# Two-branch gated attention layer with rotary embedding, sinks and layer norm

A Trainium2 kernel in raw Bass, and a series of changes to it. Each change is traced through the code, then its result is given.

The kernel streams weights through a four-slot ring, splits each block into high and low float32r parts, and forms every projection as three matmuls per pair into four PSUM accumulators. Branch A attends over blocks of 128 queries with a sink per head, and branch B combines three key groups; the gated outputs of both are then merged, projected and normalised. The attention of one iteration is interleaved with the projection matmuls of the next by `A_PLAN` and `B_PLAN`, which assign the stages `scores`, `turn_probs`, `values` and `turn_out` to block numbers. Scores sit in `ps_scores` (two banks), transposed probabilities in `ps_turn` (branch B puts two of its six blocks in `ps_scores`), and outputs in `ps_out`. Handovers between engines are ordered by counting semaphores such as `scores_ready`, `negmax_ready`, `probs_ready`, `probsT_ready` or `outT_used`, raised once per unit.

## The inputs

The reference program's inputs, by name, type and shape:

~~~text
x: float32 [1, 512, 2048]
positions: int32 [1, 512]
w_in: float32 [1, 2048, 11520]
b_gate: float32 [1, 2, 2048]
sinks: float32 [1, 16]
w_pa: float32 [1, 1024, 2048]
w_pb: float32 [1, 512, 2048]
w_out: float32 [1, 2048, 2048]
ln_g: float32 [1, 2048]
ln_b: float32 [1, 2048]
~~~

## The kernel

This version passes the check below. Parts that the changes do not touch are left out, as marked.

~~~python
from contextlib import ExitStack
import concourse.bass as bass
from concourse import mybir
F32 = mybir.dt.float32
F32R = mybir.dt.float32r
I32 = mybir.dt.int32
ALU = mybir.AluOpType
ACT = mybir.ActivationFunctionType
P = 128
SEQ = 512
D = 2048
NR = 4
KT = D // P
A_HEADS, A_KV, A_DH = 16, 2, 64
B_GROUPS, B_HEADS, B_DH = 3, 4, 128
A_WIDTH = A_HEADS * A_DH
KV_WIDTH = A_KV * A_DH
GW = B_HEADS * B_DH
QA = 0
KA = QA + A_WIDTH
GA = KA + 2 * KV_WIDTH
QB = GA + A_WIDTH
KB = QB + B_GROUPS * GW
VB = KB + B_GROUPS * GW
GB = VB + B_GROUPS * GW
MG = GB + GW
ALPHA = 2.0 ** 0.25
EPS = 1e-5
A_SCALE = A_DH ** -0.5
B_SCALE = B_DH ** -0.5
MASKED = -1.0e30
RING = 4
LOADS = 4
SLOT = 1024
PRO_JOBS = 12
A_ITERS, A_JOBS, A_UNITS = 4, 8, 8
B_JOBS, B_UNITS = 24, 4
M_ITERS, M_JOBS = 8, 12
O_ITERS, O_JOBS = 4, 8
AHEAD = 2
def job_a(i): return i * A_JOBS + PRO_JOBS
def job_b(h): return h * B_JOBS + (PRO_JOBS + A_ITERS * A_JOBS)
def job_m(n): return n * M_JOBS + (PRO_JOBS + A_ITERS * A_JOBS + B_HEADS * B_JOBS)
def job_o(n): return n * O_JOBS + (PRO_JOBS + A_ITERS * A_JOBS + B_HEADS * B_JOBS + M_ITERS * M_JOBS)
def fills_a(bank, i): return i + (1 if bank < 2 else 0)
def fills_b(bank, h): return h * (3 if bank < 3 else 2) + fills_a(bank, A_ITERS)
def fills_m(bank, n): return n * 2 + fills_b(bank, B_HEADS)
def fills_o(bank, n): return n + fills_m(bank, M_ITERS)
def unit_a(i): return i * A_UNITS
def unit_b(h): return h * B_UNITS + A_ITERS * A_UNITS
def stages(units, every, t, v, o):
    plan = {}
    for name, late in (("turn_out", o), ("values", v), ("turn_probs", t), ("scores", 0)):
        for u in range(units):
            plan.setdefault(u * every + late, []).append((name, u))
    return plan
A_PLAN = stages(A_UNITS, 3, 3, 5, 7)
B_PLAN = stages(B_UNITS, 6, 3, 5, 7)
B_PLAN_MERGE = stages(B_UNITS, 3, 2, 3, 4)
def groups(spec):
    job = 0
    for g, (jobs, banks) in enumerate(spec):
        for q in range(jobs):
            for bank in banks:
                yield job + q, g, q, bank, q == 0, q == jobs - 1
        job += jobs
A_BLOCKS = list(groups([(8, (0, 1, 2, 3))]))
B_BLOCKS = list(groups([(8, (0, 1, 2)), (8, (0, 1, 2, 3)), (8, (0, 1, 2, 3))]))
M_BLOCKS = list(groups([(4, (0, 1)), (4, (2, 3)), (2, (0, 1)), (2, (2, 3))]))
O_BLOCKS = list(groups([(8, (0, 1, 2, 3))]))
def build(nc, xT, x, pos, w_in, gate_bias, sinks, w_pa, w_pb, w_out, ln_g, ln_b, rope_rows, mask_a_in, mask_b_in, out):
    with ExitStack() as ctx:
        base = (nc.sbuf_base + 63) // 64 * 64
        fence = ctx.enter_context(nc.sbuf_tensor("arena", [P, (nc.sbuf_usable_end - base - 64) // 4], F32))
        del fence
        top = [base]
        def at(name, offset, shape, dt=F32):
            return nc.alloc_sbuf_tensor_at(name, shape, dt, offset=offset)
        def sb(name, shape, dt=F32):
            n = 4
            for s in shape[1:]:
                n *= s
            where, top[0] = top[0], top[0] + (n + 31) // 32 * 32
            assert top[0] <= nc.sbuf_usable_end
            return at(name, where, shape, dt)
        def sem(name):
            return ctx.enter_context(nc.semaphore(name))
        x_hi, x_lo = sb("x_hi", [P, KT, SEQ], F32R), sb("x_lo", [P, KT, SEQ], F32R)
        raw = sb("raw", [P, RING, SLOT])
        w_hi, w_lo = sb("w_hi", [P, RING, SLOT], F32R), sb("w_lo", [P, RING, SLOT], F32R)
        og_at = top[0]
        og_hi, og_lo = sb("og_hi", [P, 12, SEQ], F32R), sb("og_lo", [P, 12, SEQ], F32R)
        z = at("z", og_at, [P, NR, D])
        g_row, b_row = at("g_row", og_at + 4 * NR * D, [P, D]), at("b_row", og_at + 4 * (NR + 1) * D, [P, D])
        shared_at = top[0]
        q_b, k_b = sb("q_b", [P, B_GROUPS, SEQ]), sb("k_b", [P, B_GROUPS, SEQ])
        branch_at = top[0]
        v_b = sb("v_b", [P, NR, B_GROUPS * B_DH])
        mask_b = sb("mask_b", [P, NR * SEQ + 2 * P])
        probs_b = sb("probs_b", [P, SEQ + 2 * P])
        gate_b = sb("gate_b", [P, SEQ])
        q_a = at("q_a", branch_at, [P, 2, SEQ])
        gate_a = at("gate_a", branch_at + 4096, [P, 2, SEQ])
        k_a = at("k_a", branch_at + 8192, [P, A_KV, SEQ])
        v_a = at("v_a", branch_at + 12288, [P, 4, P])
        mask_a = at("mask_a", branch_at + 14336, [P, 2 * P])
        probs_a = at("probs_a", branch_at + 15360, [P, 2, 2, 2 * P + 3])
        angle, turns, rest = (at(n, shared_at + 2048 * k, [P, SEQ]) for k, n in enumerate(("angle", "turns", "rest")))
        pos_row = at("pos_row", shared_at + 3 * 2048, [P, SEQ], I32)
        k_rot = at("k_rot", shared_at + 4 * 2048, [P, SEQ])
        vT_a = at("vT_a", shared_at + 5 * 2048, [P, SEQ])
        merged = at("merged", shared_at, [P, KT, SEQ])
        probsT = sb("probsT", [P, 6, P])
        out_q = sb("out_q", [P, P])
        shifted = sb("shifted", [P, SEQ])
        tables_at = top[0]
        cos_a, sin_a, cos_b, sin_b = (sb(n, [P, SEQ]) for n in ("cos_a", "sin_a", "cos_b", "sin_b"))
        part_a, part_b = at("part_a", tables_at, [P, 2, SEQ]), at("part_b", tables_at + 4096, [P, 2, SEQ])
        ident = sb("ident", [P, P])
        rope_col = sb("rope_col", [P, 4])
        gbias = sb("gbias", [P, 2 * KT])
        sink_row = sb("sink_row", [P, A_HEADS])
        sink_pair = sb("sink_pair", [P, A_HEADS, 2])
        rowmax, negmax = sb("rowmax", [P, 2, 2]), sb("negmax", [P, 2, 2])
        denom, rdenom = sb("denom", [P, 2, 2]), sb("rdenom", [P, 2, 2])
        stats = sb("stats", [P, NR, O_ITERS, 6])
        variance, root, correction = sb("variance", [P, NR]), sb("root", [P, NR]), sb("correction", [P, NR])
        meanvar, rstd, shift = sb("meanvar", [P, NR, 2]), sb("rstd", [P, NR]), sb("shift", [P, NR])
        acc = [ctx.enter_context(nc.psum_tensor(f"acc{b}", [P, SEQ], F32)) for b in range(4)]
        ps_scores = ctx.enter_context(nc.psum_tensor("ps_scores", [P, 2 * SEQ], F32))
        ps_turn = ctx.enter_context(nc.psum_tensor("ps_turn", [P, SEQ], F32))
        ps_out = ctx.enter_context(nc.psum_tensor("ps_out", [P, SEQ], F32))
# ... lines 133 to 143 left out
        masked_ready = sem("masked_ready")
        scores_ready, rowmax_ready, negmax_ready = sem("scores_ready"), sem("rowmax_ready"), sem("negmax_ready")
        probs_ready, probsT_psum, probsT_ready = sem("probs_ready"), sem("probsT_psum"), sem("probsT_ready")
        probsT_tail, recip_ready, out_psum = sem("probsT_tail"), sem("recip_ready"), sem("out_psum")
# ... lines 148 to 161 left out
        def by_block(t):
            return t.rearrange("p (b r j) -> p r b j", b=4, r=NR)
        def by_residue(t):
            return t.rearrange("p (r b j) -> p r b j", b=4, r=NR)
        block = ctx.enter_context(nc.Block())
        @block.sync
        def _(sp):
            def job(n, first, off, pieces):
                slot = off % RING
                loads = reversed(list(pieces(raw[:, slot, :])))
                if not first:
                    sp.wait_ge(lo_done, n + (off - RING + 1))
                for dst, src in loads:
                    sp.dma_start(dst, src).then_inc(raw_in[slot], 16)
            def halves(dst, src):
                return [(dst[h:h + P // 2], src[h:h + P // 2]) for h in (0, P // 2)]
            def load_x(m):
                return lambda t: [part for k in range(2)
                                  for part in halves(t[:, SEQ * k:SEQ * k + SEQ], xT_v[:, 2 * m + k, :])]
            def load_kv(m):
                return lambda t: [(t[:, 256 * k:256 * k + 256], w_in_v[:, 4 * m + k, KA:GA]) for k in range(4)]
            def load_a(i, q):
                def pieces(t):
                    for half, col in enumerate((QA, GA)):
                        for k in range(2):
                            c = 512 * half + 256 * k
                            src = w_in_v[:, 2 * q + k, col:col + A_WIDTH].rearrange("p (v c) -> p v c", v=A_KV)
                            yield (t[:, c:c + 256].rearrange("p (v c) -> p v c", v=A_KV), src[:, :, bass.ds(i * P, P)])
                return pieces
            def load_b(h, g, q):
                def pieces(t):
                    col = (QB, KB, VB)[g]
                    for k in range(2):
                        c = (512 if g == 1 else 384) * k
                        src = w_in_v[:, 2 * q + k, col:col + B_GROUPS * GW].rearrange("p (g c) -> p g c", g=B_GROUPS)
                        dst = t[:, c:c + 384].rearrange("p (g c) -> p g c", g=B_GROUPS)
                        if g == 1:
                            yield dst, src[:, :, bass.ds(h * P, P)]
                            yield t[:, c + 384:c + 512], w_in_v[:, 2 * q + k, GB:GB + GW][:, bass.ds(h * P, P)]
                        else:
                            yield from halves(dst, src[:, :, bass.ds(h * P, P)])
                return pieces
            def load_m(n, g, q):
                def pieces(t):
                    cols = bass.ds(n * 256, 256)
                    for k in range(4):
                        if g < 2:
                            yield (t[:, 256 * k:256 * k + 256],
                                   w_in_v[:, 4 * q + k, MG + D * g:MG + D * (g + 1)][:, cols])
                        elif g == 2:
                            yield t[:, 256 * k:256 * k + 256], w_pa_v[:, 4 * q + k, cols]
                        elif k < 2:
                            yield from halves(t[:, 256 * k:256 * k + 256], w_pb_v[:, 2 * q + k, cols])
                return pieces
            def load_o(n, q):
                return lambda t: [part for k in range(2)
                                  for part in halves(t[:, 512 * k:512 * k + 512], w_out_v[:, 2 * q + k, bass.ds(n * 512, 512)])]
# ... lines 219 to 229 left out
            def iter_a(i):
                for q in range(A_JOBS):
                    job(job_a(i), False, q, load_a(i, q))
            def iter_b(h, first):
                for k in range(B_JOBS):
                    job(job_b(h), False, k, load_b(h, k // 8, k % 8))
                    if first and k == 15:
                        sp.wait_ge(og_ready, 2 * A_ITERS)
                        sp.dma_start(mask_b[:], mask_b_in).then_inc(mask_b_in_sem, 16)
            def iter_m(n):
                for k in range(M_JOBS):
                    g, q = ((0, k) if k < 4 else (1, k - 4) if k < 8 else (2, k - 8) if k < 10 else (3, k - 10))
                    job(job_m(n), False, k, load_m(n, g, q))
            def iter_o(n, first):
                for q in range(O_JOBS):
                    job(job_o(n), False, q, load_o(n, q))
                    if first and q == 3:
                        sp.wait_ge(full[3], fills_m(3, M_ITERS))
                        for r in range(NR):
                            sp.dma_start(z[:, r, :], x_v[r]).then_inc(x_in[r], 16)
                        sp.dma_start(g_row[:], ln_g.partition_broadcast(P)).then_inc(row_in, 16)
                        sp.dma_start(b_row[:], ln_b.partition_broadcast(P)).then_inc(row_in, 16)
# ... lines 252 to 271 left out
            def low(dst, slot, hi, n):
                pool.wait_ge(hi_done, n + 1)
                nc.gpsimd.tensor_tensor(dst, raw[:, slot, :], hi.bitcast(F32), ALU.subtract).then_inc(lo_done, 1)
# ... lines 275 to 289 left out
        @block.scalar
        def _(act):
            def high(n, off):
                s = off % RING
                act.wait_ge(raw_in[s], n * (16 * LOADS // RING) + 16 * LOADS * (off // RING + 1))
                act.wait_ge(slot_used, n + (off - 2 * RING - RING + 1))
                nc.scalar.activation(w_hi[:, s, :], raw[:, s, :], ACT.Copy).then_inc(hi_done, 1)
            def exps_a(u, a):
                b, j = divmod(u, 2)
                lo = P if b == 0 else 0
                act.wait_ge(negmax_ready, a + 1)
                for hh in range(2):
                    s = probs_a[:, j, hh, lo:2 * P + 1]
                    e = nc.scalar.activation(s, s, ACT.Exp, bias=negmax[:, j, hh:hh + 1], scale=A_SCALE,
                                             accum_out=denom[:, j, hh:hh + 1])
                e.then_inc(probs_ready, 1)
            def exps_b(u, a):
                act.wait_ge(negmax_ready, a + 1)
                nc.scalar.activation(probs_b[:], probs_b[:], ACT.Exp, bias=negmax[:, u % 2, 0:1], scale=B_SCALE,
                                     accum_out=denom[:, u % 2, 0:1]).then_inc(probs_ready, 1)
            def probs_out(kind, u, a):
                act.wait_ge(probsT_psum, a + 1)
                if kind == "b" or u:
                    act.wait_ge(out_psum, a)
                dst, src = probsT[:, 0:4, :], ps_turn.rearrange("p (c q) -> p c q", c=4)
                if kind == "a" and u < 2:
                    dst, src = (t.rearrange("p (v k) q -> p v k q", v=2)[:, :, 1, :] for t in (dst, src))
                nc.scalar.activation(dst, src, ACT.Copy).then_inc(probsT_ready, 1)
            def attend(kind, plan, g, first_unit):
                for stage, u in plan.get(g, ()):
                    if stage == "scores":
                        (exps_a if kind == "a" else exps_b)(u, first_unit + u)
                    if stage == "turn_probs":
                        probs_out(kind, u, first_unit + u)
            n = 0
            for m in range(4):
                for k in (2 * m, 2 * m + 1, None):
                    act.wait_ge(raw_in[n % RING], 16 * LOADS * (n // RING + 1))
                    dst = w_hi[:, m, :] if k is None else x_hi[:, 2 * k:2 * k + 2, :].rearrange("p k c -> p (k c)")
                    nc.scalar.activation(dst, raw[:, n % RING, :], ACT.Copy).then_inc(hi_done, 1)
                    n += 1
            for k, (table, col) in enumerate(((cos_b, None), (sin_b, 1), (cos_a, None), (sin_a, 3))):
                act.wait_ge(table_arg, k + 1)
                scale = 1.0 if col is None else rope_col[:, col:col + 1]
                nc.scalar.activation(table[:], rest[:], ACT.Sin, scale=scale).then_inc(table_done, 1)
            for off in range(AHEAD):
                high(job_a(0), off)
            act.wait_ge(full[1], 1)
            nc.scalar.activation(by_block(vT_a[:]), by_residue(acc[1][:]), ACT.Copy).then_inc(free[1], 1)
            def iter_a(i, with_attention):
                for g, (job, _, _, bank, _, last) in enumerate(A_BLOCKS):
                    if bank == 0:
                        high(job_a(i), job + AHEAD)
                    if with_attention:
                        attend("a", A_PLAN, g, unit_a(i - 1))
                    if not with_attention and g == 8:
                        act.wait_ge(v_turned, 1)
                        nc.scalar.activation(v_a[:], ps_turn.rearrange("p (b c) -> p b c", b=4), ACT.Copy)\
# ... lines 348 to 370 left out
            def iter_m(n, first, last_iter):
                for g, (job, group, _, bank, _, last) in enumerate(M_BLOCKS):
# ... lines 373 to 376 left out
                    if last and group < 2:
                        act.wait_ge(full[bank], fills_m(bank, n) + 1)
                        if not first and bank % 2 == 0:
                            act.wait_ge(merged_ready, n * 2)
                        part, t = (part_a, part_b)[group], bank % 2
# ... lines 382 to 386 left out
                    if last_iter and group == 2 and job == 9 and bank == 1:
                        merged_high(8, 12, 12)
                        merged_high(12, 14, 14)
            def merged_high(lo, hi, ready):
                act.wait_ge(merged_ready, ready)
                act.wait_ge(full[3], fills_m(3, M_ITERS - 1) + 1)
                nc.scalar.activation(x_hi[:, lo:hi, :], merged[:, lo:hi, :], ACT.Copy).then_inc(merged_hi_ready, 1)
            def iter_o(n, last_iter):
                for g, (job, _, _, bank, _, last) in enumerate(O_BLOCKS):
                    if bank == 0 and not (last_iter and job + AHEAD >= O_JOBS):
                        high(job_o(n), job + AHEAD)
            iter_a(0, False)
# ... lines 399 to 418 left out
        def _(dve):
            step = [0]
            def chain(instruction):
                step[0] += 1
                instruction.then_inc(table_step, 1)
                dve.wait_ge(table_step, step[0])
# ... lines 425 to 430 left out
            def reduce_angle(dst, src, unit, offset):
                chain(nc.vector.tensor_scalar(turns[:], src, 1.0 / (two_pi * unit), offset, ALU.mult, ALU.add))
                chain(nc.vector.tensor_scalar(turns[:], turns[:], magic, -magic, ALU.add, ALU.add))
                for k, c in enumerate((c1, c2, c3)):
                    chain(nc.vector.scalar_tensor_tensor(dst, turns[:], -c * unit, src if k == 0 else dst,
                                                         ALU.mult, ALU.add))
# ... lines 437 to 447 left out
            dve.wait_ge(small_in, 48)
            nc.vector.tensor_scalar(sink_pair[:, :, 0], sink_row[:], 1.0 / A_SCALE, None, ALU.mult).then_inc(sink_step, 1)
            nc.vector.tensor_scalar(sink_pair[:, :, 1], sink_row[:], -1.0, None, ALU.mult).then_inc(sink_step, 1)
            dve.wait_ge(sink_step, 2)
            dve.wait_ge(table_done, 4)
            def rope(dst, bank, filled, done, parts_done, half, cos, sin):
                dve.wait_ge(full[bank], filled)
                dve.wait_ge(rope_done, done)
                to_order, from_order = (by_block, by_residue) if half == 32 else (lambda t: t, lambda t: t)
                nc.vector.tensor_tensor(to_order(dst), from_order(acc[bank][:]), from_order(cos[:]), ALU.mult)\
                    .then_inc(rope_parts, 1)
                parts = P // half
                for k in range(parts):
                    to, frm = slice(half * k, half * (k + 1)), slice(half * (k ^ 1), half * ((k ^ 1) + 1))
                    last = nc.vector.tensor_tensor(to_order(shifted[to, :]), from_order(acc[bank][frm, :]),
                                                   from_order(sin[frm, :]), ALU.mult)
                    last.then_inc(free[bank] if k == parts - 1 else rope_parts, 1)
                dve.wait_ge(rope_parts, parts_done)
                dve.wait_ge(free[bank], filled)
                nc.vector.tensor_tensor(dst, dst, shifted[:], ALU.add).then_inc(rope_done, 1)
            parts_a, parts_b = 4, 2
            def mask_max_a(u, a):
                b, j = divmod(u, 2)
                lo = P if b == 0 else 0
                dve.wait_ge(scores_ready, a + 1)
                if u >= 2:
                    dve.wait_ge(probsT_psum, a - 1)
                nc.vector.tensor_copy(probs_a[:, j, :, 2 * P:2 * P + 1], probs_a[:, j, :, 2 * P + 1:2 * P + 2])
                masked = probs_a[:, j, :, lo:2 * P]
                nc.vector.tensor_tensor(masked, ps_scores[:].rearrange("p (h k) -> p h k", h=2)[:, :, lo:2 * P],
                                        mask_a[:, lo:2 * P].unsqueeze(1).to_broadcast([P, 2, 2 * P - lo]), ALU.add)\
                    .then_inc(masked_ready, 1)
                dve.wait_ge(masked_ready, a + 1)
                nc.vector.tensor_reduce(rowmax[:, j, :], masked, mybir.AxisListType.X, ALU.max).then_inc(rowmax_ready, 1)
                dve.wait_ge(rowmax_ready, a + 1)
                nc.vector.scalar_tensor_tensor(negmax[:, j, :], rowmax[:, j, :], -A_SCALE, probs_a[:, j, :, 2 * P + 2],
                                               ALU.mult, ALU.min).then_inc(negmax_ready, 1)
            def mask_max_b(u, a):
                dve.wait_ge(scores_ready, a + 1)
                dve.wait_ge(probsT_psum, a)
                nc.vector.tensor_tensor(probs_b[:, 0:SEQ], ps_scores[:, 0:SEQ], mask_b[:, u * SEQ:(u + 1) * SEQ], ALU.add)
                nc.vector.tensor_tensor(probs_b[:, SEQ:SEQ + 2 * P], ps_scores[:, SEQ:SEQ + 2 * P],
                                        mask_b[:, NR * SEQ:NR * SEQ + 2 * P], ALU.add).then_inc(masked_ready, 1)
                dve.wait_ge(masked_ready, a + 1)
                nc.vector.tensor_reduce(rowmax[:, u % 2, 0:1], probs_b[:], mybir.AxisListType.X, ALU.max)\
                    .then_inc(rowmax_ready, 1)
                dve.wait_ge(rowmax_ready, a + 1)
                nc.vector.tensor_scalar(negmax[:, u % 2, 0:1], rowmax[:, u % 2, 0:1], -B_SCALE, None, ALU.mult)\
                    .then_inc(negmax_ready, 1)
            def probs_tail(u, a, h):
                dve.wait_ge(probsT_psum, a + 1)
                dve.wait_ge(out_psum, a)
                nc.vector.tensor_copy(probsT[:, 4:6, :], ps_scores[:, SEQ + 2 * P:2 * SEQ].rearrange("p (c q) -> p c q", c=2))\
                    .then_inc(probsT_tail, 1)
            def scale_out(kind, u, a):
                j = u % 2
# ... lines 504 to 508 left out
                if kind == "a":
                    shape = [P, 2, A_DH]
                    nc.vector.tensor_tensor(out_q[:].rearrange("p (h d) -> p h d", h=2),
                                            ps_out[:, 0:P].rearrange("p (h d) -> p h d", h=2),
# ... lines 513 to 517 left out
            def split_gated(kind, gated, tile, done):
                hi, lo = (t[:, bass.ds(tile, 1), :].rearrange("p t s -> p (t s)") for t in (og_hi, og_lo))
                if kind == "a":
                    hi, lo, gated = by_residue(hi), by_residue(lo), by_block(gated)
                nc.vector.tensor_copy(hi, gated).then_inc(og_hi_ready, 1)
                dve.wait_ge(og_hi_ready, done + 1)
                nc.vector.tensor_tensor(lo, gated, hi.bitcast(F32), ALU.subtract).then_inc(og_ready, 1)
            def gate_out(kind, u, a, i):
                dve.wait_ge(outT_psum, a + 1)
                b, j = divmod(u, 2)
                g = gate_a[:, j, b * P:(b + 1) * P] if kind == "a" else gate_b[:, u * P:(u + 1) * P]
                nc.vector.tensor_tensor(g, ps_out[:, P:2 * P], g, ALU.mult).then_inc(outT_used, 1)
                if kind == "a" and b == 3:
                    dve.wait_ge(outT_used, a + 1)
                    split_gated(kind, gate_a[:, j, :], i + A_ITERS * j, i * 2 + j)
                if kind == "b" and u == 3:
                    dve.wait_ge(outT_used, a + 1)
                    split_gated(kind, gate_b[:], i + 2 * A_ITERS, i + 2 * A_ITERS)
            def attend(kind, plan, g, first_unit, i):
                if kind == "a" and g == 0:
                    nc.vector.tensor_copy(probs_a[:, :, :, 2 * P + 1:2 * P + 3].rearrange("p j v c -> p (j v) c"),
                                          sink_pair[:, bass.ds(i * 4, 4), :]).then_inc(sink_set, 1)
                    dve.wait_ge(sink_set, i + 1)
                if kind == "b" and g == 0:
                    dve.wait_ge(mask_b_in_sem, 16)
                for stage, u in plan.get(g, ()):
                    a = first_unit + u
                    if stage == "scores":
                        (mask_max_a if kind == "a" else mask_max_b)(u, a)
                    elif stage == "turn_probs" and kind == "b":
                        probs_tail(u, a, i)
                    elif stage == "values":
                        scale_out(kind, u, a)
                    elif stage == "turn_out":
                        gate_out(kind, u, a, i)
            def gate(dst, src, bank, done):
                dve.wait_ge(sig_ready, done + 1)
                nc.vector.tensor_tensor(dst, src, dst, ALU.mult).then_inc(free[bank], 1)
            rope(k_rot[:], 0, 1, 0, parts_a, 32, cos_a, sin_a)
            dve.wait_ge(rope_done, 1)
            for kv in range(A_KV):
                for hh in range(2):
                    nc.vector.tensor_copy(k_a[A_DH * hh:A_DH * hh + A_DH, kv, :], k_rot[A_DH * kv:A_DH * kv + A_DH, :])\
                        .then_inc(rope_done, 1)
            def iter_a(i, with_attention):
                for g, (job, _, _, bank, _, last) in enumerate(A_BLOCKS):
                    if with_attention:
                        attend("a", A_PLAN, g, unit_a(i - 1), i - 1)
                    if last and bank < 2:
                        if with_attention and bank == 0:
                            dve.wait_ge(scores_ready, unit_a(i))
                        rope(q_a[:, bank, :], bank, fills_a(bank, i) + 1, i * 2 + (5 + bank),
                             i * (2 * parts_a) + parts_a * (bank + 2), 32, cos_a, sin_a)
                    elif last:
                        gate(by_block(gate_a[:, bank - 2, :]), by_residue(acc[bank][:]), bank, i * 2 + (bank - 2))
            all_a = parts_a * (1 + 2 * A_ITERS)
            def iter_b(h, first):
                for g, (job, group, _, bank, _, last) in enumerate(B_BLOCKS):
# ... lines 576 to 579 left out
                    if last and group < 2 and bank < 3:
                        if not first and group == 0 and bank == 0:
                            dve.wait_ge(scores_ready, unit_b(h))
                        tile = h * (6 * parts_b) + (all_a + parts_b * (3 * group + bank + 1))
# ... lines 584 to 587 left out
            def iter_m(n, first):
                for g, (job, group, _, bank, _, last) in enumerate(M_BLOCKS):
# ... lines 590 to 594 left out
                    if last and group >= 2:
# ... lines 596 to 600 left out
                        if group == 3:
                            dve.wait_ge(free[bank], fills_m(bank, n) + 2)
                            dve.wait_ge(free[t], fills_m(t, n) + 2)
                            nc.vector.tensor_tensor(merged[:, bass.ds(n * 2 + t, 1), :].rearrange("p k c -> p (k c)"),
                                                    part_a[:, t, :], part_b[:, t, :], ALU.add).then_inc(merged_ready, 1)
                    if isinstance(n, int) and n == M_ITERS - 1 and group == 3 and job == 10 and bank == 3:
                        for c in range(3):
                            merged_low(4 * c, 4 * c + 4, c + 1)
                        merged_low(12, 14, 4)
            def merged_low(lo, hi, ready):
                dve.wait_ge(merged_hi_ready, ready)
                nc.vector.tensor_tensor(x_lo[:, lo:hi, :], merged[:, lo:hi, :], x_hi[:, lo:hi, :].bitcast(F32),
                                        ALU.subtract).then_inc(merged_lo_ready, 1)
            def iter_o(n, last_iter):
                for r in range(NR):
                    dve.wait_ge(full[r], fills_o(r, n) + 1)
                    if isinstance(n, int) and n == 0:
                        dve.wait_ge(x_in[r], 16)
                    chunk = z[:, r, bass.ds(n * SEQ, SEQ)]
# ... lines 620 to 622 left out
                    nc.vector.bn_stats(stats[:, r, bass.ds(n, 1), :].rearrange("p n s -> p (n s)"), chunk)\
                        .then_inc(stats_ready, 1)
                    if not last_iter:
                        continue
                    dve.wait_ge(stats_ready, NR * n + r + 1)
# ... lines 628 to 647 left out
            def gain(r):
                if r == 0:
                    dve.wait_ge(row_in, 32)
                dve.wait_ge(centred, r + 1)
                nc.vector.tensor_tensor(z[:, r, :], z[:, r, :], g_row[:], ALU.mult).then_inc(scaled, 1)
# ... lines 653 to 667 left out
        @block.tensor
        def _(pe):
            started = [False]
            def products(bank, pairs, cols, start, stop, new_job):
                n = 3 * len(pairs)
                k = 0
                for s_hi, s_lo, m_hi, m_lo in pairs:
                    for s, m in ((s_hi, m_hi), (s_hi, m_lo), (s_lo, m_hi)):
                        ins = nc.tensor.matmul(acc[bank][:, 0:cols], s, m, start=start and k == 0, stop=stop and k == n - 1)
                        if k == 0 and new_job and started[0]:
                            ins.then_inc(slot_used, 1)
                        started[0] = True
                        k += 1
                if stop:
                    ins.then_inc(full[bank], 1)
            def x_moving(k):
                return x_hi[:, k, :], x_lo[:, k, :]
            def scores_a(u):
                b, j = divmod(u, 2)
                for hh in range(2):
                    rows, c = slice(A_DH * hh, A_DH * hh + A_DH), hh * SEQ
                    lo = P if b == 0 else 0
                    last = nc.tensor.matmul(ps_scores[:, c + lo:c + 2 * P], q_a[rows, j, b * P:b * P + P],
                                            k_a[rows, j, (b - 1) * P + lo:(b + 1) * P], start=True, stop=True)
                last.then_inc(scores_ready, 1)
            def scores_b(u):
                q = slice(u * P, u * P + P)
                nc.tensor.matmul(ps_scores[:, 0:SEQ], q_b[:, 0, q], k_b[:, 0, :], start=True, stop=True)
                nc.tensor.matmul(ps_scores[:, SEQ:SEQ + P], q_b[:, 1, q], k_b[:, 1, q], start=True, stop=True)
                nc.tensor.matmul(ps_scores[:, SEQ + P:SEQ + 2 * P], q_b[:, 2, q], k_b[:, 2, q], start=True, stop=True)\
                    .then_inc(scores_ready, 1)
            def attend(kind, plan, g, first_unit, i):
                for stage, u in plan.get(g, ()):
                    a = first_unit + u
                    if stage == "scores":
                        if kind == "a":
                            if u == 0:
                                pe.wait_ge(rope_done, i * 2 + 7)
                            if u:
                                pe.wait_ge(negmax_ready, a)
                            scores_a(u)
                        else:
                            if u == 0:
                                pe.wait_ge(rope_done, i * 6 + (2 * A_ITERS + 5 + 6))
                            pe.wait_ge(negmax_ready, a)
                            if not u == 0:
                                pe.wait_ge(probsT_tail, a - unit_b(0))
                            scores_b(u)
                    elif stage == "turn_probs":
                        pe.wait_ge(probs_ready, a + 1)
                        if kind == "b" or u:
                            pe.wait_ge(probsT_ready, a)
                        if kind == "a":
                            b, j = divmod(u, 2)
                            for hh in range(2):
                                for kb in ((1,) if b == 0 else (0, 1)):
                                    c = (2 * hh + kb) * P
                                    last = nc.tensor.transpose(ps_turn[:, c:c + P], probs_a[:, j, hh, kb * P:kb * P + P],
                                                               ident[:])
                        else:
                            for c in range(6):
                                dst = ps_turn[:, c * P:c * P + P] if c < 4 else ps_scores[:, (c + 2) * P:(c + 3) * P]
                                last = nc.tensor.transpose(dst, probs_b[:, c * P:c * P + P], ident[:])
                        last.then_inc(probsT_psum, 1)
                    elif stage == "values":
                        pe.wait_ge(probsT_ready, a + 1)
                        if kind == "b" or u:
                            pe.wait_ge(outT_used, a)
                        if kind == "a":
                            b, j = divmod(u, 2)
                            kbs = (1,) if b == 0 else (0, 1)
                            for hh in range(2):
                                for kb in kbs:
                                    last = nc.tensor.matmul(ps_out[:, A_DH * hh:A_DH * hh + A_DH], probsT[:, 2 * hh + kb, :],
                                                            v_a[:, b - 1 + kb, A_DH * j:A_DH * j + A_DH],
                                                            start=kb == kbs[0], stop=kb == 1)
                        else:
                            pe.wait_ge(probsT_tail, a - unit_b(0) + 1)
                            if u == 0:
                                for bank in range(4):
                                    pe.wait_ge(free[bank], fills_b(bank, i + 1))
                            for c in range(6):
                                tile, grp = (c, 0) if c < 4 else (u, c - 3)
                                last = nc.tensor.matmul(ps_out[:, 0:P], probsT[:, c, :], v_b[:, tile, grp * P:grp * P + P],
                                                        start=c == 0, stop=c == 5)
                        last.then_inc(out_psum, 1)
                    else:
                        pe.wait_ge(out_scaled, a + 1)
                        nc.tensor.transpose(ps_out[:, P:2 * P], out_q[:], ident[:]).then_inc(outT_psum, 1)
            for m in range(4):
                pe.wait_ge(lo_done, 3 * m + 3)
                for bank in range(2):
                    pairs = []
                    for k in range(4):
                        c = slice(256 * k + P * bank, 256 * k + P * bank + P)
                        pairs.append((w_hi[:, m, c], w_lo[:, m, c], *x_moving(4 * m + k)))
                    products(bank, pairs, SEQ, m == 0, m == 3, bank == 0)
            def ready(n, off):
                pe.wait_ge(lo_done, n + (off + 1))
            def iter_a(i, with_attention):
                for g, (job, _, q, bank, first, last) in enumerate(A_BLOCKS):
                    if with_attention:
                        attend("a", A_PLAN, g, unit_a(i - 1), i - 1)
                    elif g == 8:
                        pe.wait_ge(free[1], 1)
                        pe.wait_ge(ident_step, 2)
                        for b in range(4):
                            t = nc.tensor.transpose(ps_turn[:, b * P:b * P + P], vT_a[:, b * P:b * P + P], ident[:])
                        t.then_inc(v_turned, 1)
                    if bank == 0:
                        ready(job_a(i), job)
                    if first and not (not with_attention and bank >= 2):
                        pe.wait_ge(free[bank], fills_a(bank, i))
                    s, (half, j) = job % RING, divmod(bank, 2)
                    pairs = []
# ... lines 783 to 786 left out
            def iter_b(h, first_iter):
                for g, (job, group, q, bank, first, last) in enumerate(B_BLOCKS):
# ... lines 789 to 794 left out
                    if first:
                        pe.wait_ge(free[bank], fills_b(bank, h) + (group - (1 if bank == 3 else 0)))
                    s = job % RING
                    pairs = []
                    for k in range(2):
                        if group == 2:
                            c, r = slice(384 * k, 384 * k + 384), slice(bank * P, bank * P + P)
                            kk = 2 * q + k
                            pairs.append((x_hi[:, kk, r], x_lo[:, kk, r], w_hi[:, s, c], w_lo[:, s, c]))
# ... lines 804 to 807 left out
            def iter_m(n, first_iter):
                for g, (job, group, q, bank, first, last) in enumerate(M_BLOCKS):
# ... lines 810 to 813 left out
                    if first:
                        pe.wait_ge(free[bank], fills_m(bank, n) + group // 2)
                        if first_iter and bank % 2 == 0 and group >= 2:
                            pe.wait_ge(og_ready, (8, 12)[group - 2])
                    s, t = job % RING, bank % 2
                    pairs = []
                    for k in range(4 if group < 3 else 2):
                        c = slice(256 * k + P * t, 256 * k + P * t + P)
                        if group < 2:
                            moving = x_moving(4 * q + k)
# ... lines 824 to 828 left out
            def iter_o(n, first_iter):
                for job, _, q, bank, first, last in O_BLOCKS:
                    if bank == 0:
                        ready(job_o(n), job)
                        if first_iter:
                            pe.wait_ge(merged_lo_ready, (1, 1, 2, 2, 3, 3, 4, 5)[q])
                    if first:
                        pe.wait_ge(free[bank], fills_o(bank, n))
                    s, r = job % RING, slice(bank * P, bank * P + P)
                    pairs = [(x_hi[:, 2 * q + k, r], x_lo[:, 2 * q + k, r], w_hi[:, s, 512 * k:512 * k + 512],
                              w_lo[:, s, 512 * k:512 * k + 512]) for k in range(2)]
                    products(bank, pairs, SEQ, first, last, bank == 0)
            iter_a(0, False)
            pe.wait_ge(v_a_ready, 1)
            with pe.Fori(1, A_ITERS) as i:
                iter_a(i, True)
            iter_b(0, True)
            with pe.Fori(1, B_HEADS) as h:
                iter_b(h, False)
            iter_m(0, True)
            with pe.Fori(1, M_ITERS) as n:
                iter_m(n, False)
            iter_o(0, True)
            with pe.Fori(1, O_ITERS) as n:
                iter_o(n, False)
def kernel(x, positions, w_in, b_gate, sinks, w_pa, w_pb, w_out, ln_g, ln_b):
# ... lines 855 to 883 left out
    args = [nc.dram_tensor(n, a.shape, mybir.dt.from_np(a.dtype), kind="ExternalInput").ap() for n, a in arrays.items()]
    out = nc.dram_tensor("out", (1, SEQ, D), F32, kind="ExternalOutput").ap()
# ... lines 886 to 889 left out
~~~

## The check

Each version is built for the chip and then run in the instruction-level simulator with its race detector on. The run must end, and the outputs must be finite and agree with the reference within bounds. A version can fail by a data race (a PSUM bank conflict among them), a semaphore race, a deadlock, NaN or inf, wrong values, a read of memory that it has not written, or a refusal by the build. The simulator fills memory that was never written with NaN and refuses most reads of bytes that still belong to an earlier tile.

## Change 1, to the kernel above

~~~diff
--- before.py
+++ after.py
@@ -307,9 +307,9 @@
                 act.wait_ge(negmax_ready, a + 1)
                 nc.scalar.activation(probs_b[:], probs_b[:], ACT.Exp, bias=negmax[:, u % 2, 0:1], scale=B_SCALE,
                                      accum_out=denom[:, u % 2, 0:1]).then_inc(probs_ready, 1)
-            def probs_out(kind, u, a):
+            def probs_out(kind, u, a, static):
                 act.wait_ge(probsT_psum, a + 1)
-                if kind == "b" or u:
+                if not (static and u == 0 and kind == "a"):
                     act.wait_ge(out_psum, a)
                 dst, src = probsT[:, 0:4, :], ps_turn.rearrange("p (c q) -> p c q", c=4)
                 if kind == "a" and u < 2:
@@ -320,7 +320,7 @@
                     if stage == "scores":
                         (exps_a if kind == "a" else exps_b)(u, first_unit + u)
                     if stage == "turn_probs":
-                        probs_out(kind, u, first_unit + u)
+                        probs_out(kind, u, first_unit + u, isinstance(first_unit, int) and first_unit == 0)
             n = 0
             for m in range(4):
                 for k in (2 * m, 2 * m + 1, None):
@@ -703,8 +703,8 @@
                         if kind == "a":
                             if u == 0:
                                 pe.wait_ge(rope_done, i * 2 + 7)
-                            if u:
-                                pe.wait_ge(negmax_ready, a)
+                            if u >= 2:
+                                pe.wait_ge(negmax_ready, a - 1)
                             scores_a(u)
                         else:
                             if u == 0:
@@ -715,7 +715,7 @@
                             scores_b(u)
                     elif stage == "turn_probs":
                         pe.wait_ge(probs_ready, a + 1)
-                        if kind == "b" or u:
+                        if not (isinstance(a, int) and a == 0):
                             pe.wait_ge(probsT_ready, a)
                         if kind == "a":
                             b, j = divmod(u, 2)
@@ -731,7 +731,7 @@
                         last.then_inc(probsT_psum, 1)
                     elif stage == "values":
                         pe.wait_ge(probsT_ready, a + 1)
-                        if kind == "b" or u:
+                        if not (isinstance(a, int) and a == 0):
                             pe.wait_ge(outT_used, a)
                         if kind == "a":
                             b, j = divmod(u, 2)
~~~

The change loosens the `negmax_ready` wait before `scores_a` by one unit and adds `u == 0` waits on `probsT_ready`, `outT_used` and `out_psum`. Two things are to be checked: whether `mask_max_a` has finished reading the previous unit's `ps_scores` before `scores_a` overwrites those columns, and whether each added wait is met by increments that do not themselves depend on it.

`A_PLAN` puts `scores` of unit u at block 3u, `turn_probs` at 3u + 3, `values` at 3u + 5 and `turn_out` at 3u + 7, and lists `turn_probs` ahead of `scores` within a block. So at block 3u the tensor engine first passes `pe.wait_ge(probs_ready, a + 1)` for unit u − 1. `exps_a` raised that count after `negmax_ready`, which `mask_max_a` raises only after waiting on `masked_ready`, the increment of the instruction that read `ps_scores`. The looser wait removes no order. For `u = 0`, unit 7's `turn_probs` at block 24 of the preceding iteration plays the same part.

At `u == 0`, let `a` be 8k. `values` of unit 8k − 1 already waited for `probsT_ready` to reach 8k. `outT_used` reaches 8k through `gate_out`, fed last by the transpose at block 28 of the preceding iteration. `out_psum` reaches 8k from its block 26. All these precede unit 8k in program order and wait on nothing from it. When k is 0 the waits ask for 0.

Verdict: it passes the check.

Result: the version passed the check.

## Change 2, to the kernel above

~~~diff
--- before.py
+++ after.py
@@ -703,8 +703,8 @@
                         if kind == "a":
                             if u == 0:
                                 pe.wait_ge(rope_done, i * 2 + 7)
-                            if u:
-                                pe.wait_ge(negmax_ready, a)
+                            if u >= 2:
+                                pe.wait_ge(negmax_ready, a - 1)
                             scores_a(u)
                         else:
                             if u == 0:
@@ -715,7 +715,7 @@
                             scores_b(u)
                     elif stage == "turn_probs":
                         pe.wait_ge(probs_ready, a + 1)
-                        if kind == "b" or u:
+                        if not (isinstance(a, int) and a == 0):
                             pe.wait_ge(probsT_ready, a)
                         if kind == "a":
                             b, j = divmod(u, 2)
~~~

The change loosens the `negmax_ready` wait before `scores_a` by one unit and makes `turn_probs` wait on `probsT_ready` at `u == 0` inside the loop too. Two things are to be checked: whether `mask_max_a` has finished reading `ps_scores` for one unit before `scores_a` writes the next, and whether `probsT_ready` reaches `a` without needing the transposes that wait for it.

`scores_a(u)` stands at block 3u of `A_PLAN`, and `turn_probs` of unit u − 1 at 3(u − 1) + 3, the same block. `stages` appends `turn_probs` before `scores`, so the transposes' `pe.wait_ge(probs_ready, a + 1)` comes first on the tensor engine. At block 3, for instance, unit 0's `exps_a` must have finished before `scores_a(1)` issues. That `exps_a` waited for `negmax_ready`, and `mask_max_a` reached its `negmax` instruction through `masked_ready` and `rowmax_ready`, after its read of `ps_scores` completed. Every reader is thus done, although `u = 1` has no wait of its own on `negmax_ready`. At `u = 0` the wait for unit 7 at block 24 of the iteration before covers its last reader.

`probsT_ready` rises once per unit, in `probs_out`. At `u == 0` the wait asks for `a`, the earlier units only. `values` of unit `a - 1`, at block 26 of the iteration before, already contains `pe.wait_ge(probsT_ready, a + 1)` with its own number, which is the same count. The new wait is met on arrival, and in the first iteration it asks for 0.

Verdict: it passes the check.

Result: the version passed the check.

## Change 3, on top of change 2

~~~diff
--- before.py
+++ after.py
@@ -685,7 +685,7 @@
             def scores_a(u):
                 b, j = divmod(u, 2)
                 for hh in range(2):
-                    rows, c = slice(A_DH * hh, A_DH * hh + A_DH), hh * SEQ
+                    rows, c = slice(A_DH * hh, A_DH * hh + A_DH), (u % 2) * SEQ + hh * 2 * P
                     lo = P if b == 0 else 0
                     last = nc.tensor.matmul(ps_scores[:, c + lo:c + 2 * P], q_a[rows, j, b * P:b * P + P],
                                             k_a[rows, j, (b - 1) * P + lo:(b + 1) * P], start=True, stop=True)
@@ -715,7 +715,7 @@
                             scores_b(u)
                     elif stage == "turn_probs":
                         pe.wait_ge(probs_ready, a + 1)
-                        if not (isinstance(a, int) and a == 0):
+                        if kind == "b" or u:
                             pe.wait_ge(probsT_ready, a)
                         if kind == "a":
                             b, j = divmod(u, 2)
~~~

The change makes `scores_a` place both heads of a unit in one `SEQ`-wide half of `ps_scores` picked by `u % 2`, and restores the earlier `probsT_ready` condition. Two things are to be checked: whether `mask_max_a` reads the columns of `ps_scores` that `scores_a` writes for each unit, and whether `probs_out` has read `ps_turn` before the `u == 0` transposes of the next iteration overwrite it.

`mask_max_a` still splits all 1024 columns of `ps_scores` by `h=2` and reads `lo:2 * P` of each half: 128 to 255 and 640 to 767 at `u = 0`. `scores_a(0)` now writes 128 to 255 and 384 to 511, so the second half read is unwritten. That fault waits behind `scores_ready`, which the second matmul raises, so whatever is wrong between the two matmuls is met earlier.

For `ps_turn`, `values` of unit 7 waits for that unit's `probsT_ready` before the next iteration begins, so `probs_out` has read it and this place holds.

The two matmuls take `rows` 0 to 63 and 64 to 127, two different row tiles. A bank holds 512 fp32 columns, so 128 to 255 and 384 to 511 share one bank, on all 128 partitions. The loop over `hh` puts no wait between them. The Trainium skill's page on PSUM says different row tiles may not write the same bank and quadrant at the same time, and that software must order them. Here they are unordered 128-column writes, and they collide on `ps_scores`.

Verdict: it fails with a data race.

Result: the version failed with a data race.

~~~text
PsumBankConflict: PSUM bank conflict (core 0): PE WRITE(ps_scores) and the earlier PE WRITE(ps_scores) both use PSUM bank 4, partitions 0-31, and nothing orders them: the earlier instruction is PE instruction #293 and engine PE is only synchronized with PE instructions through #280. PSUM collision: two Tensor Engine matmuls from different row tiles (stationary operands at SBUF partitions 0 and 64, tiling mode 64x128) write the same PSUM bank quadrant (partitions 0-127 and 0-127) without ordering. The PE array runs different row tiles of one tiling mode concurrently; on trn2 this is NRT error 1004 (PSUM_COLLISION) at 4 or more fp32 columns per matmul and silently wrong sums at 1-2 columns. Order the two with a semaphore wait, or put them on different banks. (neuron-cc's scheduler fences such pairs, in a pass concourse does not run; Tile serializes the accesses to each PSUM bank.)
[cut]
~~~

## Change 4, on top of change 1

~~~diff
--- before.py
+++ after.py
@@ -703,8 +703,8 @@
                         if kind == "a":
                             if u == 0:
                                 pe.wait_ge(rope_done, i * 2 + 7)
-                            if u >= 2:
-                                pe.wait_ge(negmax_ready, a - 1)
+                            if u:
+                                pe.wait_ge(negmax_ready, a)
                             scores_a(u)
                         else:
                             if u == 0:
~~~

The change restores the `negmax_ready` wait on `a` before `scores_a` for every `u` above zero, keeping the added `u == 0` waits. Two things are to be checked: whether the `u == 0` waits on `probsT_ready`, `outT_used` and `out_psum` are met by work that does not depend on them, and whether `mask_max_a` has read `ps_scores` before `scores_a` overwrites it.

`turn_probs` at `u == 0` waits for `probsT_ready` to reach `a`, the count of earlier units. In the iteration before, `values` of unit 7 at block 26 waited for that same count, so it has been reached. `values` at `u == 0` waits for `outT_used`, raised by `gate_out` for unit `a - 1`; that needs `outT_psum`, raised by the transpose at block 28, earlier in the tensor engine's program. `probs_out` waits for `out_psum` to reach `a`, raised by `values` of unit `a - 1`, also at block 26. None of these sources waits on unit `a`. With `i` equal to 1, `unit_a(i - 1)` is 0 and the waits are already met.

Before `scores_a(u)` for `u` above zero, `pe.wait_ge(negmax_ready, a)` asks for one increment from each earlier unit. `mask_max_a` issues the `negmax` instruction after waits on `masked_ready` and `rowmax_ready`, so unit `a - 1` has finished reading `ps_scores`. Its scores were issued three blocks earlier, so the count arrives. At `u = 0`, unit 7's `probs_ready` wait at block 24 already implied its `negmax_ready`.

Verdict: it passes the check.

Result: the version passed the check.

## Change 5, on top of change 4

~~~diff
--- before.py
+++ after.py
@@ -480,7 +480,7 @@
                 dve.wait_ge(masked_ready, a + 1)
                 nc.vector.tensor_reduce(rowmax[:, j, :], masked, mybir.AxisListType.X, ALU.max).then_inc(rowmax_ready, 1)
                 dve.wait_ge(rowmax_ready, a + 1)
-                nc.vector.scalar_tensor_tensor(negmax[:, j, :], rowmax[:, j, :], -A_SCALE, probs_a[:, j, :, 2 * P + 2],
+                nc.vector.scalar_tensor_tensor(negmax[:, j, :], rowmax[:, j, :], -A_SCALE, probs_a[:, j, :, 2 * P + 1],
                                                ALU.mult, ALU.min).then_inc(negmax_ready, 1)
             def mask_max_b(u, a):
                 dve.wait_ge(scores_ready, a + 1)
@@ -535,7 +535,7 @@
                     split_gated(kind, gate_b[:], i + 2 * A_ITERS, i + 2 * A_ITERS)
             def attend(kind, plan, g, first_unit, i):
                 if kind == "a" and g == 0:
-                    nc.vector.tensor_copy(probs_a[:, :, :, 2 * P + 1:2 * P + 3].rearrange("p j v c -> p (j v) c"),
+                    nc.vector.tensor_copy(probs_a[:, :, :, 2 * P:2 * P + 2].rearrange("p j v c -> p (j v) c"),
                                           sink_pair[:, bass.ds(i * 4, 4), :]).then_inc(sink_set, 1)
                     dve.wait_ge(sink_set, i + 1)
                 if kind == "b" and g == 0:
~~~

The change moves the per-iteration copy of `sink_pair` to columns `2 * P` and `2 * P + 1` of `probs_a`, and takes the `negmax` operand from column `2 * P + 1`. Two things are to be checked: whether column `2 * P` holds the scaled sink at `exps_a` after the `tensor_copy` in `mask_max_a`, and whether column `2 * P + 1` holds the negated sink when `negmax` is computed.

`sink_pair[:, :, 0]` is the sink times `1.0 / A_SCALE`, that is 8 · sink, and `sink_pair[:, :, 1]` is the negated sink. The new copy in `attend` puts the first in column 256 of `probs_a` and the second in column 257. `mask_max_a` keeps its `tensor_copy`, whose destination is `2 * P:2 * P + 1` and whose source is `2 * P + 1:2 * P + 2`: it copies 257 onto 256 at every unit. Column 256 then holds −sink in place of 8 · sink. `exps_a` reads `lo:2 * P + 1` with `scale=A_SCALE`, so `denom` gains exp(−sink / 8 − max) where exp(sink − max) is due. For a sink of 1 and a max of 1 that is 0.32 in place of 1.

Column 257 keeps the negated sink: the copy only reads it, and the `exps_a` slice ends at 256. `negmax` is therefore min(−`A_SCALE` · rowmax, −sink), a proper shift, and the exponentials of the scores stay finite, as does the sink's term for moderate sinks. The denominators of all eight units in every iteration are wrong for each head whose sink is not zero, and so are the outputs scaled by them.

Verdict: it gives wrong values.

Result: the version gave wrong values.

~~~text
output 0 (1, 512, 2048): relative error 1.829e-01 (under 2e-2 is asked for); farthest at (0, 1, 1593): -6.458310604095459 for 10.403548240661621
~~~
